# A change to a kernel

A Trainium2 kernel in Tile. Each change is traced through the code before it is run; then its result is given, and at the end why.

## The inputs

From the reference program:

~~~python
D_MODEL = 2048
BATCH = 1
SEQ = 256
DEPTH = 2
N_EVEN = (DEPTH + 1) // 2
N_ODD = DEPTH // 2
A_HEADS = 8
A_DK = 128
A_DV = 128
A_QK = A_HEADS * A_DK
A_WIDTH = A_HEADS * A_DV
B_HEADS = 8
B_DK = 128
B_DV = 128
B_QK = B_HEADS * B_DK
B_WIDTH = B_HEADS * B_DV
CONV_K = 4
CHUNK = 64
EVEN_IN = 2 * A_QK + 2 * A_WIDTH + 2 * B_QK + 2 * B_WIDTH + 2 * B_HEADS
EVEN_OUT = A_WIDTH + B_WIDTH
C_HEADS = 16
C_GROUPS = 4
C_HPG = C_HEADS // C_GROUPS
C_DK = 128
C_DV = 128
C_Q = C_HEADS * C_DK
C_KV = C_GROUPS * C_DK
CMP_LEN = 32
CMP_STRIDE = 16
SEL_BLOCK = 64
N_SEL = 8
WINDOW = 512
Q_BLOCK = 128
SEL_Q_BLOCK = 64
SEL_FORCE = 1e4
ODD_IN = C_Q + 6 * C_KV + 3 * C_HEADS
ODD_OUT = C_HEADS * C_DV
D_FF = -(-8 * D_MODEL // (3 * 256)) * 256
NORM_EPS = 1e-6
NEG_INF = -1e30
kernel_name = 'hybrid_hgrn2_gdn_nsa_sandwich'
_drawn_inputs = setup_inputs
def setup_inputs(seed: int = 0) -> dict:
    key = jax.random.key(seed)
    ks = jax.random.split(key, 20)
    f32 = jnp.float32
    nrm = lambda k, shape: jax.random.normal(k, shape, f32)
    w = lambda k, shape, fan_in: nrm(k, shape) * fan_in ** -0.5
    dt = jnp.exp(jax.random.uniform(ks[6], (N_EVEN, B_HEADS), f32, np.log(1e-3), np.log(1e-1)))
    return {
        'x': nrm(ks[0], (BATCH, SEQ, D_MODEL)),
        'norm_g': 1.0 + 0.05 * nrm(ks[1], (DEPTH, 4, D_MODEL)),
        'ab_w_in': w(ks[2], (N_EVEN, D_MODEL, EVEN_IN), D_MODEL),
        'hgrn_lb_logits': 0.5 * nrm(ks[3], (N_EVEN, A_QK)),
        'gdn_conv_w': w(ks[4], (N_EVEN, CONV_K, 2 * B_QK + B_WIDTH), CONV_K),
        'gdn_a_log': jnp.log(jax.random.uniform(ks[5], (N_EVEN, B_HEADS), f32, 1.0, 16.0)),
        'gdn_dt_bias': dt + jnp.log(-jnp.expm1(-dt)),
        'hgrn_norm_g': 1.0 + 0.05 * nrm(ks[7], (N_EVEN, A_DV)),
        'gdn_norm_g': 1.0 + 0.05 * nrm(ks[8], (N_EVEN, B_DV)),
        'ab_w_out': w(ks[9], (N_EVEN, EVEN_OUT, D_MODEL), EVEN_OUT),
        'nsa_w_in': w(ks[10], (N_ODD, D_MODEL, ODD_IN), D_MODEL),
        'nsa_cmp_pos': 0.1 * nrm(ks[11], (N_ODD, 2, CMP_LEN, C_DK)),
        'nsa_cmp_w1': w(ks[12], (N_ODD, 2, CMP_LEN * C_DK, C_DK), CMP_LEN * C_DK),
        'nsa_cmp_w2': w(ks[13], (N_ODD, 2, C_DK, C_DK), C_DK),
        'nsa_w_out': w(ks[14], (N_ODD, ODD_OUT, D_MODEL), ODD_OUT),
        'ffn_w_gu': w(ks[15], (DEPTH, D_MODEL, 2 * D_FF), D_MODEL),
        'ffn_w_down': w(ks[16], (DEPTH, D_FF, D_MODEL), D_FF),
    }
def setup_inputs(seed=0):
    import zlib
    import numpy as np
    out = dict(_drawn_inputs(seed))
    spreads = {}
    factors = {}
    for name, (base, spread) in spreads.items():
        noise = np.random.default_rng([zlib.crc32(name.encode()), seed]).standard_normal(out[name].shape)
        drawn = base * np.exp(spread * noise) if base else spread * noise
        out[name] = __import__('jax').numpy.asarray(drawn.astype(out[name].dtype))
    for name, factor in factors.items():
        out[name] = (out[name] * factor).astype(out[name].dtype)
    return out
~~~

## The kernel

This version passes the check below. Parts that the changes do not touch are left out, as marked.

~~~python
import math
from contextlib import ExitStack
import numpy as np
import concourse.bass as bass
import concourse.tile as tile
from concourse import mybir
F32 = mybir.dt.float32
F32R = mybir.dt.float32r
I32 = mybir.dt.int32
U8 = mybir.dt.uint8
AF = mybir.ActivationFunctionType
OP = mybir.AluOpType
PSUM = bass.MemoryType.PSUM
DRAM = bass.MemoryType.DRAM
TABLES = {AF.Exp: "natural_log_exp_and_others", AF.Ln: "natural_log_exp_and_others",
          AF.Silu: "silu_and_others", AF.Sigmoid: "sigmoid_and_others"}
P = 128
T = 256
NT = T // P
D = 2048
DT = D // P
H = 8
D_FF = 5632
FT = D_FF // P
F_CUTS = (0, 15, 30, 44)
EPS = 1e-6
KC = 8
GRP = 4
# ... lines 29 to 35 stand in the diff
CH = KC * P
BIG = 1e30
NC_HEADS = 16
G = 4
HPG = 4
CMP_LEN = 32
CMP_STRIDE = 16
NCMP = (T - CMP_LEN) // CMP_STRIDE + 1
QSCALE = P ** -0.5
K0 = [0, 1, 2, 3, 8, 9, 10, 11, 12, 13, 4, 5, 14, 15, 6, 7]
LEVELS = (1, 2, 4, 8, 16, 32, 64)
C_ID, C_ONES, C_UC, C_UP, C_SF = range(5)
N_CONST = 5
B = 32
SMALL = [m for m in LEVELS if m < B]
class Clock:
    def __init__(self):
        self.at = dict(tensor=0.0, scalar=0.0, vector=0.0, gpsimd=0.0, sync=0.0)
        self.seen = {}
        self.chain = None
    @staticmethod
    def latency(a, b):
        if a == b == "tensor":
            return 0.0
        if a == "sync":
# ... lines 61 to 63 left out
    def span(ap):
        row = ap.ap[0][0]
        lo = ap.offset % row
        return lo, lo + 1 + sum((n - 1) * s for s, n in ap.ap[1:])
# ... lines 68 to 80 left out
    def wait(self, t):
# ... lines 82 to 90 left out
class Timed:
# ... lines 92 to 94 left out
    def enter(self, op, a, kw):
        if op == "dma_start":
            x, load = (kw["out"], True) if kw["out"].space != DRAM else (kw["in_"], False)
# ... lines 98 to 102 left out
        aps = list(enumerate(a)) + list(kw.items())
# ... lines 104 to 106 left out
        if self.name == "tensor":
            passes = 2 if op == "transpose" else 1 if kw["rhs"].dtype == F32R else 4
# ... lines 109 to 113 left out
    def __getattr__(self, op):
        f = getattr(self.engine, op)
        def timed(*a, **kw):
            self.enter(op, a, kw)
            return f(*a, **kw)
# ... lines 119 to 126 left out
class Weights:
    def __init__(self, nc, raw_pool, hi_pool, lo_pool):
# ... lines 129 to 131 left out
        self.raw, self.there, self.parts = {}, {}, {}
        self.loaded = self.split = self.used = self.live = self.held = 0
    def add(self, src):
        kn, c = src.shape[1], src.shape[2]
        step = max(1, min(kn, CH // 2 // c, KC // 2))
        for k in range(0, kn, step):
            self.items.append((len(self.loads), k, min(step, kn - k), k + step >= kn))
        self.loads.append(src)
    def _load(self):
        src = self.loads[self.loaded]
        n = src.shape[1] * src.shape[2]
        raw = self.raw_pool.tile([P, CH], F32, name="raw", tag="raw")
        self.nc.sync.dma_start(out=raw[:, :n], in_=src.rearrange("p k c -> p (k c)"))
        self.raw[self.loaded], self.there[self.loaded] = raw, self.nc.clock.at["sync"] + 2.0
        self.loaded += 1
        self.live += 1
    def top_up(self, limit=NRAW):
        while self.loaded < len(self.loads) and self.live < limit:
            self._load()
    def _split(self):
        nc, i = self.nc, self.split
        ld, k, kn, last = self.items[i]
        while self.loaded <= ld:
            self._load()
        c = self.loads[ld].shape[2]
        w = self.raw[ld][:, k * c:(k + kn) * c]
# ... lines 158 to 163 left out
        if last:
            del self.raw[ld]
# ... lines 166 to 168 left out
    def prepare(self, n):
        while self.split < min(self.used + n, len(self.items)) and self.held < NSPLIT:
# ... lines 171 to 174 left out
    def take(self):
        i = self.used
        while self.split <= i:
# ... lines 178 to 186 left out
def trunk(tc, I, out, depth=2, parts=("mix", "ffn")):
    clock = Clock()
    nc = TimedCore(tc.nc, clock)
    with ExitStack() as ctx:
        def pool(name, bufs, **kw):
            return ctx.enter_context(tc.tile_pool(name=name, bufs=bufs, **kw))
# ... lines 193 to 201 left out
        S = {}
        def start(gens, steps):
            gens.append(Chain(clock, steps))
        def advance(gens, n, always=False):
            slack = SLACK if gens is soon else SLACK_Q
            for g in gens[:n]:
                if always:
                    clock.wait(g.ready - slack)
# ... lines 210 to 214 left out
        def flush(*lists):
            for gens in lists:
                while gens:
                    advance(gens, len(gens) if gens is soon else 3, always=True)
        def pause(n):
            for _ in range(n):
                yield
        def later(n, steps):
            yield from pause(n)
            yield from steps
# ... lines 225 to 227 left out
        def grab(tag):
            while held[tag] >= 2:
# ... lines 230 to 233 left out
        def ps_tile():
            while live[0] >= 4:
# ... lines 236 to 238 left out
            if len(freed) > 3:
                clock.wait(freed.pop(0))
# ... lines 241 to 259 left out
        def room(n):
            while True:
# ... lines 262 to 268 left out
        def products(src, xs, done, extra=False):
            kt, m = src.shape[1], src.shape[2]
            KH = KC // 2
            for k0 in range(0, kt, KC):
                W.add(src[:, k0:min(k0 + KC, kt)])
            def run():
                if extra:
                    ps = px([P, 2 * T])
                    spare.add(id(ps))
                else:
                    ps = ps_tile()
                for k0 in range(0, kt, KH):
                    ws = W.take()
                    for i, (wh, wl) in enumerate(ws):
                        k = k0 + i
                        x = xs(k)
                        first, last = k == 0, k == kt - 1
                        if done:
                            nc.tensor.matmul(ps[:m], lhsT=wh, rhs=x, start=first, stop=False)
                            nc.tensor.matmul(ps[:m, T:], lhsT=wl, rhs=x[:, :T], start=False, stop=last)
                        else:
                            for w, xx in ((wh, x[:, :T]), (wh, x[:, T:]), (wl, x[:, :T])):
                                nc.tensor.matmul(ps[:, :T], lhsT=w, rhs=xx, start=first and w is wh and xx.offset == x.offset,
                                                 stop=last and w is wl)
                        if i == len(ws) - 1:
                            W.free()
                            if done or not last:
                                W.prepare(LOOK if done else NSPLIT)
                        tick()
                if done:
                    start(soon, done(ps))
                else:
                    S["last"] = ps
            plan.append(run)
        def group(src, xs, done, lead=1):
            kt = src.shape[1]
            k0, step = 0, CH // (GRP * P)
            while k0 < kt:
                kn = min(step, kt - k0) if W.loads else 1
                W.add(src[:, k0:k0 + kn])
                k0 += kn
            def run():
                pss = []
                for ks in (range(lead), *([k] for k in range(lead, kt))):
                    ws = [(k, xs(k), *W.take()[0]) for k in ks]
                    for j in range(GRP):
                        b = slice(j * P, (j + 1) * P)
                        if j == len(pss):
                            pss.append(ps_tile())
                        for k, x, wh, wl in ws:
                            nc.tensor.matmul(pss[j], lhsT=wh[:, b], rhs=x, start=k == 0, stop=False)
                            nc.tensor.matmul(pss[j][:, T:], lhsT=wl[:, b], rhs=x[:, :T], start=False, stop=k == kt - 1)
                        if lead > 1 and k < lead:
                            tick()
                    for _ in ks:
                        W.free()
                    W.prepare(LOOK)
                    tick()
# ... lines 327 to 337 stand in the diff
                    nc.gpsimd.tensor_copy(w[:, :, 0], x)
                    yield
                    nc.gpsimd.tensor_sub(w[:, :, 1], x, w[:, :, 0].bitcast(F32))
# ... lines 341 to 346 stand in the diff
                ps = px([P, 2 * T])
                spare.add(id(ps))
                while S["split"] < len(S["nw"]):
                    advance(queue, 3, always=True)
                for k in range(kt):
                    w = S["nw"][2 * k // kt][:, k % (kt // 2)]
                    nc.tensor.matmul(ps[:2 * m], lhsT=w.rearrange("p a m -> p (a m)"), rhs=xs(k),
                                     start=k == 0, stop=k == kt - 1)
                    W.prepare(LOOK)
                    tick()
                start(soon, done(ps))
            plan.append(run)
        def products_nat(src, xs, done):
            kt, w = src.shape[1], src.shape[2]
            for k0 in range(0, kt, CH // w):
                W.add(src[:, k0:k0 + CH // w])
            step = CH // 2 // w
            def run():
                pss = [ps_tile() for _ in range(NT)]
                for k0 in range(0, kt, step):
                    ws = W.take()
                    for i, (wh, wl) in enumerate(ws):
                        k = k0 + i
                        x = xs(k)
                        for t in range(NT):
# ... lines 372 to 381 left out
        h = big.tile([P, DT, T], F32, name="h")
        ng = cst.tile([P, 8, DT], F32, name="ng")
# ... lines 384 to 386 left out
        def load_inputs():
# ... lines 388 to 392 left out
            nc.sync.dma_start(out=ng, in_=I["ng"])
            for k in range(0, DT, 2):
                nc.sync.dma_start(out=h[:, k:k + 2], in_=I["x"][:, k:k + 2])
                W.top_up(1 + k // 2)
            nc.sync.dma_start(out=cm, in_=I["cm"])
# ... lines 398 to 403 left out
        def act(out, in_, func, **kw):
            use_table(func)
            nc.scalar.activation(out, in_, func, **kw)
# ... lines 407 to 415 left out
        def split(x, src, scale=None):
# ... lines 417 to 425 left out
        def rsqrt(y, src, scale, tag):
# ... lines 427 to 431 left out
            nc.vector.tensor_scalar(v, src, scale, EPS, op0=OP.mult, op1=OP.add)
            nc.vector.scalar_tensor_tensor(t, v, -0.5, y, op0=OP.mult, op1=OP.mult)
            nc.vector.tensor_mul(t, t, y)
            nc.vector.scalar_tensor_tensor(y, t, 1.5, y, op0=OP.add, op1=OP.mult)
        class Sum:
# ... lines 437 to 440 left out
            def add(self, src, eng=nc.gpsimd):
                if self.n == 0:
                    nc.scalar.activation(self.acc, src, AF.Square)
                else:
                    sq = ev.tile([P, T], F32, name="sq", tag="sq")
                    nc.scalar.activation(sq, src, AF.Square)
                    if self.n == DT - 1:
                        self.last = sq
                    else:
                        eng.tensor_add(self.acc, self.acc, sq)
                self.n += 1
# ... lines 452 to 454 left out
                                     start=first and t == 0, stop=not first and t == NT - 1)
            def rows(self, p, rc):
                for t in range(NT):
                    nc.tensor.matmul(p[:, t * P:(t + 1) * P], lhsT=rc[:, t:t + 1].to_broadcast([P, P]), rhs=ident,
                                     start=True, stop=True)
            def rstd(self):
                p = px([P, 2 * T])
                self.columns(p, self.acc, True)
                self.columns(p, self.last, False)
                rc = ev.tile([P, NT], F32, name="rc", tag="rc")
                yield
                rsqrt(rc, p[:, T:T + NT], 1.0 / D, "n")
                yield
                yield
                self.rows(p, rc)
                self.r = rc, p[:, :T]
        class Operand:
            def __init__(self, j):
                self.xs = big.tile([P, DT, 2 * T], F32R, name="xs", tag="xs")
                self.sum, self.n, self.m, self.j, self.r = Sum(), 0, 0, j, None
            def __call__(self, k):
                while self.n < min(k + AHEAD, DT):
                    n = self.n
                    if n == 0:
# ... lines 479 to 485 stand in the diff
                    if n == 0 and "m" in S:
                        nc.scalar.copy(S["m"][2], S["m"][1])
# ... lines 488 to 494 stand in the diff
                        soon[-1].ready = clock.at["gpsimd"]
                return self.xs[:, k]
            def rstd(self):
                yield
                yield from self.sum.rstd()
                rc, p = self.sum.r
                r = ev.tile([P, T], F32, name="rn", tag="rn", bufs=1)
                nc.scalar.copy(r, p)
                self.r = rc, r
        def scaled(k):
            if "m" in S:
                m, p, r = S["m"]
                if k < 3:
                    nc.vector.tensor_mul(m[:, k], m[:, k], p)
                else:
                    nc.gpsimd.tensor_mul(m[:, k], m[:, k], r)
        def residual(k):
            if "m" in S:
                nc.vector.tensor_add(h[:, k], h[:, k], S["m"][0][:, k])
        def X(k):
            return S["x"](k)
        def ready():
            while S["x"].r is None:
                yield
# ... lines 519 to 527 left out
        def end_of_sum(j, first):
            flush(queue, soon)
            s, ps, n = S["ms"], S.pop("last"), DT - 1
# ... lines 531 to 545 left out
            ps_free(ps)
            s.rows(p, rc)
            warm(junk, WARM[2])
            S["m"] = S["mt"], p[:, :T], ev.tile([P, T], F32, name="rn", tag="rn", bufs=1)
        def start_sum():
            S["mt"] = big.tile([P, DT, T], F32, name="m", tag="m")
            S["ms"] = Sum()
        def m_done(n, j, first=True, last=True):
            def steps(ps):
                m = S["mt"][:, n]
                if first:
                    evac(ps, m)
                else:
                    t = ev.tile([P, T], F32, name="t", tag="t", bufs=1)
                    evac(ps, t)
                    nc.gpsimd.tensor_add(m, m, t)
                if last:
                    yield
                    S["ms"].add(m)
                    nc.gpsimd.tensor_scalar(m, m, ng[:, j, n:n + 1], None, op0=OP.mult)
                yield
            return steps
        def out_proj(wide, src, j):
            call(start_sum)
            OS = lambda k: S["os"](k)
# ... lines 571 to 577 stand in the diff
            call(end_of_sum, j, True)
        def ffn(layer):
            gu, dn = I[f"gu{layer}"], I[f"dn{layer}"]
            A = lambda k: S["act"][:, k]
            def new_act():
                flush(soon)
                S["act"] = S["idle"] = big.tile([P, DT, 2 * T], F32R, name="os", tag="os")
            def gate_done(f):
                def steps(ps):
                    yield from ready()
                    r = row()
                    yield from grab("g")
                    g = S["g", f] = ev.tile([P, T], F32, name="g", tag="g")
                    evac(ps, g, r)
                    yield
                    act(g, g, AF.Silu)
                    yield
                return steps
            def up_done(f, dst):
                def steps(ps):
                    yield from ready()
                    r = row()
                    yield from grab("u")
                    u = ev.tile([P, T], F32, name="u", tag="u")
                    evac(ps, u, r)
                    yield
                    nc.gpsimd.tensor_mul(u, u, S.pop(("g", f)))
                    drop("g")
                    yield
                    split(S["act"][:, dst], u)
                    drop("u")
                    yield
                return steps
            call(new_operand, 4 * layer + 2)
            for c in range(len(F_CUTS) - 1):
                f0, f1 = F_CUTS[c], F_CUTS[c + 1]
                call(new_act)
                f = f0
                if c == 0:
                    group(I[f"gug{layer}"], X, [gate_done(0), up_done(0, 0), gate_done(1), up_done(1, 1)])
                    f = 2
                for f in range(f, f1):
                    products(gu[f], X, gate_done(f), extra=f == 2)
                    products(gu[FT + f], X, up_done(f, f - f0))
# ... lines 622 to 631 stand in the diff
            call(end_of_sum, 4 * layer + 3, False)
        def four(ap):
            return ap[:, None, :].to_broadcast([P, 4, P])
        def head_norm(on, dst, g):
            mx = S["mx"]
            ss = mx.tile([P, 4], F32, name="ss", tag="ss", bufs=2)
            rs = mx.tile([P, 4], F32, name="rs", tag="rs", bufs=2)
            for i in range(4):
                junk = ev.tile([P, T], F32, name="sq", tag="sq")
                nc.scalar.activation(junk[:, :P], on[:, i], AF.Square, accum_out=ss[:, i:i + 1])
            yield
            rsqrt(rs, ss, 1.0 / P, "h")
            yield
            yield
            for i in range(4):
                nc.vector.tensor_scalar(on[:, i], on[:, i], rs[:, i:i + 1], None, op0=OP.mult)
            yield
            yield
            pt = px([P, 4, P])
            for i in range(4):
                nc.tensor.transpose(pt[:, i], on[:, i], ident)
            nc.vector.tensor_scalar(dst, pt.rearrange("p (h t) c -> p h (t c)", t=NT), g, None, op0=OP.mult)
            yield
        def four_b(ap):
            return ap[:, None, :].to_broadcast([P, 4, B])
        DIAGONAL = [slice(b, b + B) for b in range(0, P, B)]
        def blocks(m):
            return [(slice(b, b + m), slice(b + m, b + 2 * m)) for b in range(0, P, 2 * m)]
        def open_pool(name):
            S["mctx"] = ExitStack()
            S["mx"] = S["mctx"].enter_context(tc.tile_pool(name=name, bufs=1))
        def close_pool():
            S.pop("mctx").close()
        def even_mixer():
            w = I["w0"]
            E = {}
            def setup():
                open_pool("mx0")
                new_operand(0)
                mx = S["mx"]
                E["ar"] = big.tile([P, DT, T], F32, name="ar", tag="m")
                os = E["os"] = S["idle"] = big.tile([P, DT, 2 * T], F32R, name="os", tag="os")
                def operand(k):
                    if ("os", K0[k]) not in E:
                        flush(queue, soon)
                    return os[:, K0[k]]
                S["os"] = operand
                E["small"] = small = mx.tile([P, 64], F32, name="small")
                nc.gpsimd.dma_start(out=small[:, 0:16], in_=I["hd"])
                nc.gpsimd.dma_start(out=small[:, 16:18], in_=I["gn"])
                nc.gpsimd.dma_start(out=small[:, 18:26], in_=I["lb"])
# ... lines 683 to 689 stand in the diff
                return S["mx"].tile(shape, F32, name="w2", tag="w2", bufs=4)
            def scalars(ps):
                mx, small = S["mx"], E["small"]
                yield from ready()
                masks = E["ar"][:, 0, :(len(SMALL) + 1) * B].rearrange("p (a c) -> p a c", c=B).bitcast(I32)
                nc.gpsimd.dma_start(out=masks, in_=I["mk"])
                nc.gpsimd.tensor_copy(mk, masks[:, 1:])
                nc.gpsimd.tensor_copy(idb, masks[:, 0])
                yield from grab("u")
                ba = ev.tile([P, T], F32, name="u", tag="u")
                evac(ps, ba[:32], row(), m=32)
                yield
                E["lb"], E["oml"] = lb, oml = small[:, 26:34], small[:, 34:42]
                e1 = small[:, 42:50]
                nc.vector.tensor_sub(lb, small[:, 18:26], small[:, 18:26])
                act(lb, lb, AF.Exp)
                nc.vector.reciprocal(e1, lb)
                nc.vector.tensor_mul(lb, lb, e1)
                nc.vector.tensor_sub(lb, lb, lb)
                nc.vector.tensor_scalar(oml, lb, -1.0, 1.0, op0=OP.mult, op1=OP.add)
                yield
                yield
                pt = px([P, 4, P])
                for t in range(NT):
# ... lines 714 to 724 left out
                nc.vector.tensor_scalar(beta, beta, 1.0, None, op0=OP.add)
# ... lines 726 to 741 left out
                yield from pause(6)
# ... lines 743 to 755 left out
            def gdn_done(p, hh, j, n):
                def steps(ps):
# ... lines 758 to 761 left out
                    yield from ready()
                    yield from grab("g")
# ... lines 764 to 771 left out
                    for a in range(3):
                        nc.vector.scalar_tensor_tensor(y, z[:, a:a + T], cw[:, c, a:a + 1], y,
                                                       op0=OP.mult, op1=OP.add)
# ... lines 775 to 778 left out
            def gdn_mix(p):
# ... lines 780 to 782 left out
                while E.get("busy") or "scalars" not in E:
# ... lines 784 to 851 left out
                yield from pause(5)
# ... lines 853 to 911 left out
                for hh in range(2):
                    b = 2 * hh + 1
                    nc.vector.scalar_tensor_tensor(vn[:, b], py[:, b - 1], ea[:, 1, heads[hh]:heads[hh] + 1], vn[:, b],
                                                   op0=OP.mult, op1=OP.add)
# ... lines 916 to 930 left out
                for hh in range(2):
                    b = 2 * hh + 1
                    nc.vector.scalar_tensor_tensor(on[:, b], pr[:, b - 1], rq[:, hh, 1:2], on[:, b],
                                                   op0=OP.mult, op1=OP.add)
                yield
                yield from finish(on, H + heads[0], E["small"][:, 17:18], "busy")
# ... lines 937 to 953 left out
            def hgrn_mix(p):
# ... lines 955 to 959 left out
                for hh in range(2):
                    hd = heads[hh]
                    nc.vector.tensor_scalar(f[:, hh], f[:, hh], oml[:, hd:hd + 1], lb[:, hd:hd + 1],
                                            op0=OP.mult, op1=OP.add)
                act(l, f, AF.Ln)
                nc.vector.tensor_scalar(f, f, -1.0, 1.0, op0=OP.mult, op1=OP.add)
# ... lines 966 to 1031 left out
                yield from finish(on, heads[0], E["small"][:, 16:17])
            def finish(on, h0, g, flag=None):
                if h0 < H:
                    o = E["vi"][:, :, h0 * P:(h0 + 2) * P]
                else:
                    o = S["mx"].tile([P, 2, T], F32, name="oT", tag="oT", bufs=2)
                yield from head_norm(on, o, g)
                E[flag] = False
                E["o", h0] = o
            def gate_done(h0, i):
                def steps(ps):
                    if i == 0:
                        while E.get("gs", 0) >= 2:
# ... lines 1045 to 1047 left out
                    while ("gs", h0) not in E:
# ... lines 1049 to 1054 left out
                    while ("o", h0) not in E:
# ... lines 1056 to 1066 left out
            group(I["wg0"], X, [gdn_done(0, hh, j, (40, 32)[j] + hh) for hh in range(2) for j in range(2)])
            products_narrow(DT, 16, X, scalars)
            def gdn_proj(p):
                for hh in range(2):
                    for j, blk in enumerate((40, 32, 48)):
                        n = blk + 2 * p + hh
                        if p > 0 or j == 2:
                            products(w[n], X, gdn_done(p, hh, j, n), extra=p + hh == 0)
            def hgrn_proj(p):
                for hh in range(2):
                    for j, blk in ((1, 8), (0, 0)):
                        products(w[blk + 2 * p + hh], X, hgrn_done(p, hh, j))
            def gates(h0):
                n0 = 24 + h0 if h0 < H else 56 + h0 - H
                for i in range(2):
                    products(w[n0 + i], X, gate_done(h0, i))
            def values(b):
                products_nat(I["wi"][b], X, v_done(b))
            for what in "G0 V0 H0 G1 g8 H1 g0 G2 V1 H2 G3 H3 g10 g2 g12 g4 g14 g6".split():
                dict(G=gdn_proj, V=values, H=hgrn_proj, g=gates)[what[0]](int(what[1:]))
            out_proj(I["wog0"], I["wo0"], 1)
            call(close_pool)
        def odd_mixer():
            w = I["w1"]
            E = {}
            SEG = ((0, 128), (128, 144), (144, 272), (272, 288), (288, 544), (544, 800))
            def setup():
                open_pool("mx1")
                new_operand(4)
                mx = S["mx"]
                ar = big.tile([P, DT, T], F32, name="ar", tag="m")
                E["vs"] = ar[:, 0:8].rearrange("p (a t b) c -> p a t (b c)", a=2, t=NT)
                E["bias"] = ar[:, 8:16].rearrange("p (i b) c -> p i (b c)", i=2)
                tmp = big.tile([P, 2 * DT, T], F32, name="tmp", tag="os")
                E["kc"] = tmp[:, 0:8].rearrange("p (a g) t -> p a g t", a=2)
# ... lines 1102 to 1112 stand in the diff
                E["rq"] = mx.tile([P, T], F32, name="rq")
# ... lines 1114 to 1120 stand in the diff
                def steps(ps):
                    yield from ready()
                    evac(ps, E["kc"][:, a, g], row())
                    E["c", a] = E["c", a] + 1
                return steps
            def load_compress(i):
                nc.gpsimd.dma_start(out=E["cw"][i % 4], in_=I["cw1"][i // 4][:, i % 4 * KC:(i % 4 + 1) * KC])
            def compress():
                sm, hid = E["sm"], E["hid"]
                yield from ready()
                for i in range(4):
                    load_compress(i)
                    yield from pause(8)
                for a in range(2):
                    while E["c", a] < G:
                        yield
                    ph = px([P, 2 * T])
                    hv = ph[:, 0:G * NCMP].rearrange("p (g j) -> p g j", g=G)
                    for half in range(2):
                        c0 = 1 + CMP_LEN * a + 16 * half
                        nc.vector.tensor_add(E["kp"][:, half].rearrange("p g (b s) -> p (g b) s", s=16),
                                             E["kc"][:, a].rearrange("p g (b s) -> p (g b) s", s=16),
                                             sm[:, None, c0:c0 + 16].to_broadcast([P, G * 16, 16]))
                        yield
                    for i in range(4):
# ... lines 1146 to 1156 left out
                    yield from second(a, ph)
            def second(a, ph):
                hid, w2, kcmp, vcmp = E["hid"], E["w2"], E["kcmp"], E["vcmp"]
                if a == 0:
                    kv = ph[:, 64:64 + G * NCMP]
                    nc.tensor.matmul(kv, lhsT=w2[:, 0], rhs=hid[:, 0], start=True, stop=True)
                    nc.vector.tensor_copy(kcmp[:, :, 0:NCMP], kv.rearrange("p (g j) -> p g j", g=G))
                else:
                    pv = px([P, G, P])
                    for g in range(G):
                        nc.tensor.matmul(pv[:NCMP, g], lhsT=hid[:, 1, g], rhs=w2[:, 1], start=True, stop=True)
                    nc.scalar.copy(vcmp[:NCMP], pv[:NCMP])
                yield
            def gl_done(ps):
                gt = E["gt"]
                yield from ready()
                nc.vector.tensor_scalar(E["rq"], row(), QSCALE, None, op0=OP.mult)
                yield from grab("u")
# ... lines 1175 to 1188 left out
                nc.vector.tensor_scalar(gt[:, :, 1], gt[:, :, 1], E["sm"][:, 0:1], None, op0=OP.mult)
# ... lines 1190 to 1198 left out
            def start_heads():
                flush(soon, queue)
                os = E["os"] = S["idle"] = big.tile([P, DT, 2 * T], F32R, name="os", tag="os")
# ... lines 1202 to 1206 left out
            def ks_done(g):
                def steps(ps):
                    kk = E["kk", g] = S["mx"].tile([P, 528], F32, name="kk", tag="kk", bufs=2)
                    yield from grab("u")
# ... lines 1211 to 1235 left out
            def attend(g, pair):
# ... lines 1237 to 1242 left out
                def bias_of(i):
                    b = E["bias"][:, i, 0:800]
                    nc.gpsimd.tensor_scalar(b, E["ds"].rearrange("p a b -> p (a b)"),
# ... lines 1246 to 1255 left out
                def head(i):
                    bias = bias_of(i)
                    yield from after(q[:, i], kk[:, 0:528])
                    yield from room(2)
# ... lines 1260 to 1263 left out
                    for j, (c0, c1) in enumerate(SEG):
                        src = p0[:, c0:c1] if j < 4 else p1[:, c0 - 288:c1 - 288]
                        nc.vector.tensor_tensor_reduce(out=sc[:, c0:c1], in0=src, in1=bias[:, c0:c1], scale=1.0,
                                                       scalar=-3e38, op0=OP.add, op1=OP.max,
# ... lines 1268 to 1282 left out
                    yield from room(2)
                    pa, pb = px([P, 4, P]), px([P, 4, P])
                    for j, c in enumerate((0, 416, 144, 544)):
                        nc.tensor.transpose(pa[:, j], sc[:, c:c + P], ident)
                    for j, c in enumerate((288, 672)):
                        nc.tensor.transpose(pb[:, j], sc[:, c:c + P], ident)
                    for j, c in enumerate((128, 272)):
                        nc.tensor.transpose(pb[:16, 2 + j], sc[:, c:c + 16], ident)
                    nc.scalar.copy(pt0[:, :, i], pa.rearrange("p (a t) c -> p a (t c)", a=2))
                    nc.vector.tensor_copy(pt1[:, :, i], pb[:, 0:2])
                    nc.vector.tensor_copy(ptc[:, i], pb[:16, 2:4].rearrange("p t c -> p (t c)"))
                    yield
                yield from head(0)
                while ("two", g, pair) not in E:
                    yield
                yield from head(1)
                yield from room(1)
                po = px([P, 2, T])
                e = slice(g * P, (g + 1) * P)
                for a in range(2):
                    nc.tensor.matmul(po, lhsT=vs[:, a, 0, e], rhs=pt0[:, a], start=a == 0, stop=False)
                yield
                nc.tensor.matmul(po, lhsT=vcmp[:NCMP, g], rhs=ptc[:NCMP], start=False, stop=False)
                for a in range(2):
                    nc.tensor.matmul(po[:, :, P:], lhsT=vs[:, a, 1, e], rhs=pt1[:, a], start=False, stop=a == 1)
                yield
                split(os[:, h0:h0 + 2], po)
# ... lines 1310 to 1318 stand in the diff
            for g in range(G):
                products(w[24 + g], X, ks_done(g))
                products(w[32 + g], X, kw_done(g))
                for pair in range(2):
                    for i in range(2):
                        products(w[HPG * g + 2 * pair + i], X, q_done(g, pair, i))
            out_proj(I["wog1"], I["wo1"], 5)
            call(close_pool)
        def write_out():
            m, p, r = S["m"]
            nc.scalar.copy(r, p)
            def some(eng, row, k0, k1):
                eng.tensor_mul(m[:, k0:k1], m[:, k0:k1], row[:, None, :].to_broadcast([P, k1 - k0, T]))
                eng.tensor_add(h[:, k0:k1], h[:, k0:k1], m[:, k0:k1])
                nc.sync.dma_start(out=out[:, k0:k1], in_=h[:, k0:k1])
            for i in range(6):
                some(nc.vector, p, 2 * i, min(2 * i + 2, DT - 5))
                if i < 5:
                    some(nc.gpsimd, r, DT - 5 + i, DT - 4 + i)
        for layer in range(depth):
            if "mix" in parts:
                even_mixer() if layer % 2 == 0 else odd_mixer()
            if "ffn" in parts:
                ffn(layer)
        call(write_out)
# ... lines 1344 to 1378 left out
def layout(x, norm_g, ab_w_in, hgrn_lb_logits, gdn_conv_w, gdn_a_log, gdn_dt_bias, hgrn_norm_g,
# ... lines 1380 to 1382 left out
    a["x"] = np.ascontiguousarray(x[0].T.reshape(DT, P, T).transpose(1, 0, 2))
    a["ng"] = np.ascontiguousarray(norm_g.reshape(8, DT, P).transpose(2, 0, 1))
# ... lines 1385 to 1388 left out
    a["wba"] = _wide(w0[:, 8192:8208], 16)[0]
    a["wg0"] = _wide(np.concatenate([w0[:, c:c + P] for c in (5120, 4096, 5248, 4224)], 1), 512)[0]
    a["wog0"] = np.ascontiguousarray(_wide(ab_w_out[0][:, :GRP * P], GRP * P)[0][:, K0])
# ... lines 1392 to 1399 left out
    a["wgl"] = _wide(w1[:, 5120:5168], 48)[0]
    a["wg1"] = _wide(w1[:, 2048:2560], 512)[0]
    a["wog1"] = _wide(nsa_w_out[0][:, :GRP * P], GRP * P)[0]
    a["wo1"] = _tiles(nsa_w_out[0])
    a["cw1"] = np.ascontiguousarray(nsa_cmp_w1[0].reshape(2, CMP_LEN, P, P).transpose(0, 2, 1, 3))
    a["cw2"] = np.ascontiguousarray(nsa_cmp_w2[0].transpose(1, 0, 2))
    i = np.arange(P)
    a["sm"] = np.ascontiguousarray(np.concatenate(
        [(i >= CMP_LEN - 1).astype(np.float32)[:, None], nsa_cmp_pos[0].transpose(2, 0, 1).reshape(P, 2 * CMP_LEN)], 1))
    a["ds"] = _distances()
    for l in range(2):
        a[f"gu{l}"] = _tiles(ffn_w_gu[l])
        a[f"dn{l}"] = _tiles(ffn_w_down[l])
        a[f"gug{l}"] = _wide(np.concatenate([ffn_w_gu[l][:, c:c + P] for c in (0, D_FF, P, D_FF + P)], 1), GRP * P)[0]
        a[f"dng{l}"] = _wide(ffn_w_down[l][:, :GRP * P], GRP * P)[0]
    return a
def kernel(**inputs):
    import concourse.bacc as bacc
    from concourse.bass_utils import run_bass_kernel_spmd
# ... lines 1419 to 1422 left out
    out = nc.dram_tensor("out_h", (P, DT, T), F32, kind="ExternalOutput").ap()
# ... lines 1424 to 1428 left out
~~~

## The check

Each version is built for the chip and then run in the instruction-level simulator with its race detector on. The run must end, and the outputs must be finite and agree with the reference within bounds. A version can fail by a data race, a semaphore race, a deadlock, NaN or inf, wrong values, a read of memory that it has not written, or a refusal by the build. The simulator fills memory that was never written with NaN and refuses most reads of bytes that still belong to an earlier tile. Tile gives a tile its slot at its first write; tiles of one tag take their slots in the order in which the code first writes them, while other ready work may be reordered; a deadlock over slots is found when the kernel is built.

## Change 1, to the kernel above

~~~diff
--- before.py
+++ after.py
@@ -29,7 +29,8 @@
 NRAW = 4
 NSPLIT = 9
 LOOK = 6
-AHEAD, MA, RA = 2, 2, 2
+DV = 2
+AHEAD, MA, RA = 2, 3, 3
 WARM = (1, 4, 10, 6)
 SLACK = 0.0
 SLACK_Q = -0.4
@@ -327,11 +328,13 @@
                 for j, ps in enumerate(pss):
                     start(soon, later(2 * j, done[j](ps)))
             plan.append(run)
-        def narrow_weights(src, raw, **kw):
+        def narrow_weights(src, raw, wait, **kw):
             kt, m = src.shape[1], src.shape[2]
             ws = S["nw"] = [S["mx"].tile([P, kt // 2, 2, m], F32R, name="nw", bufs=2, **kw) for _ in range(2)]
-            nc.gpsimd.dma_start(out=raw, in_=src)
             def steps():
+                if wait:
+                    yield from pause(wait)
+                    nc.gpsimd.dma_start(out=raw, in_=src)
                 yield from pause(8)
                 for i, w in enumerate(ws):
                     x = raw[:, i * kt // 2:(i + 1) * kt // 2]
@@ -341,6 +344,8 @@
                     S["split"] = i + 1
                     yield
             S["split"] = 0
+            if not wait:
+                nc.gpsimd.dma_start(out=raw, in_=src)
             start(queue, steps())
         def products_narrow(kt, m, xs, done):
             def run():
@@ -479,7 +484,7 @@
                         scaled(0)
                         residual(0)
                         self.m = self.a = 1
-                    while self.m < min(n + (MA if self.m < 3 else 5), DT):
+                    while self.m < min(n + (MA if self.m < 3 or n == 0 else 5), DT):
                         scaled(self.m)
                         self.m += 1
                     split(self.xs[:, n], h[:, n], ng[:, self.j, n:n + 1])
@@ -488,7 +493,7 @@
                     while self.a < min(n + RA, DT):
                         residual(self.a)
                         self.a += 1
-                    self.sum.add(h[:, n])
+                    self.sum.add(h[:, n], nc.vector if n < DV and "m" in S else nc.gpsimd)
                     self.n += 1
                     if self.n == DT:
                         start(soon, self.rstd())
@@ -571,7 +576,7 @@
             group(wide, OS, [m_done(n, j) for n in range(GRP)], lead=3)
             for n in range(GRP, DT):
                 if n < DT - 1:
-                    products(src[n], OS, m_done(n, j))
+                    products(src[n], OS, m_done(n, j), extra=n == GRP)
                 else:
                     call(use_table, AF.Ln)
                     products(src[n], OS, None)
@@ -622,10 +627,10 @@
                 if c == 0:
                     call(start_sum)
                 mk_done = lambda n: m_done(n, 4 * layer + 3, c == 0, f1 == FT)
-                group(I[f"dng{layer}"][:, f0:f1], A, [mk_done(n) for n in range(GRP)])
+                group(I[f"dng{layer}"][:, f0:f1], A, [mk_done(n) for n in range(GRP)], lead=3)
                 for n in range(GRP, DT):
                     if f1 < FT or n < DT - 1:
-                        products(dn[n][:, f0:f1], A, mk_done(n))
+                        products(dn[n][:, f0:f1], A, mk_done(n), extra=n == GRP)
                     else:
                         call(use_table, AF.Ln)
                         products(dn[n][:, f0:f1], A, None)
@@ -683,7 +688,7 @@
                 E["cw"] = mx.tile([P, 24, 4], F32, name="cw")
                 nc.gpsimd.dma_start(out=E["cw"], in_=I["cw"])
                 E["vi"] = mx.tile([P, NT, H * P], F32, name="vi")
-                narrow_weights(I["wba"], E["ar"][:, DT - 1].rearrange("p (k m) -> p k m", m=16), tag="oT")
+                narrow_weights(I["wba"], E["ar"][:, DT - 1].rearrange("p (k m) -> p k m", m=16), 0, tag="oT")
             def view(i):
                 return E["ar"][:, 2 * i:2 * i + 2].rearrange("p a (b c) -> p (a b) c", b=2)
             def w2tile(shape):
@@ -1102,11 +1107,11 @@
                 E["kp"] = tmp[:, 8:16].rearrange("p (i g) t -> p i g t", i=2)
                 E["cw"] = [tmp[:, k:k + 4].rearrange("p a (b c) -> p (a b) c", c=P) for k in range(16, 32, 4)]
                 E["ds"] = mx.tile([P, 2, 400], F32, name="ds")
-                nc.gpsimd.dma_start(out=E["ds"], in_=I["ds"])
+                nc.sync.dma_start(out=E["ds"], in_=I["ds"])
                 E["sm"] = mx.tile([P, 1 + 2 * CMP_LEN], F32, name="sm")
-                nc.gpsimd.dma_start(out=E["sm"], in_=I["sm"])
+                nc.sync.dma_start(out=E["sm"], in_=I["sm"])
                 E["w2"] = mx.tile([P, 2, P], F32, name="w2c")
-                nc.gpsimd.dma_start(out=E["w2"], in_=I["cw2"])
+                nc.sync.dma_start(out=E["w2"], in_=I["cw2"])
                 E["hid"] = mx.tile([P, 2, G, NCMP], F32, name="hid")
                 E["kcmp"] = mx.tile([P, G, 16], F32, name="kcmp")
                 E["vcmp"] = mx.tile([16, G, P], F32, name="vcmp")
@@ -1114,7 +1119,7 @@
                 E["gt"] = mx.tile([P, NC_HEADS, 6], F32, name="gt")
                 nc.gpsimd.memset(E["kcmp"], 0.0)
                 E["c", 0] = E["c", 1] = 0
-                narrow_weights(I["wgl"], tmp[:, 8:11].rearrange("p a c -> p (a c)").rearrange("p (k m) -> p k m", m=48),
+                narrow_weights(I["wgl"], tmp[:, 8:11].rearrange("p a c -> p (a c)").rearrange("p (k m) -> p k m", m=48), 16,
                                tag="pt0")
                 start(queue, compress())
             def c_done(a, g):
@@ -1310,9 +1315,9 @@
                 E["os", h0] = E["os", h0 + 1] = True
             call(setup)
             group(I["wg1"], X, [c_done(0, g) for g in range(G)])
-            products_narrow(DT, 48, X, gl_done)
             for g in range(G):
                 products(w[20 + g], X, c_done(1, g), extra=g == 0)
+            products_narrow(DT, 48, X, gl_done)
             for a in range(2):
                 products_nat(I["wv"][a], X, v_done(a))
             call(start_heads)
~~~

### Trace

1. Hunks in order.
- Constants: new `DV = 2`; `MA` and `RA` go from 2 to 3.
- `narrow_weights`: new `wait`; a nonzero value moves the DMA into `raw` inside `steps()`, after `pause(wait)`.
- `Operand.__call__`: the lookahead of `scaled` at `n == 0`; `sum.add` uses `nc.vector` for `n < DV`. Touches `m` (tag "m"), `h`, PSUM row `p`, tile `r` (tag "rn").
- `out_proj` and `ffn`: `extra=n == GRP` takes PSUM through `px`; the down `group` gets `lead=3`.
- Even `setup`: `wait` 0.
- Odd `setup`: loads of `ds`, `sm`, `w2` move to `nc.sync`; `wait` 16 with `raw = tmp[:, 8:11]`.
- Odd plan: `products_narrow(DT, 48, X, gl_done)` moves behind the four `c_done(1, g)` products.

2. Is `r` read before `nc.scalar.copy(S["m"][2], S["m"][1])` writes it? At `n = 0`, `scaled(0)` and `residual(0)` run and `m = 1`. The bound is `min(0 + 3, 16) = 3` for every `m`, because of `or n == 0`. So `scaled(1)` and `scaled(2)` run, both with `k < 3`, on `nc.vector` from `p`. The copy into `r` follows. At `n = 1`, `m = 3` and the bound is 6, so `scaled(3..5)` read `r` on GpSimd after the copy. The added clause `or n == 0` closes this. GpSimd only reads `r` in SBUF.

3. Does `residual(a)` come after `scaled(a)` and before `split` of `h[:, a]`?
- `n = 0`: residuals 1 and 2, with `m = 3`.
- `n = 1`: residual 3, with `m = 6`.
- `n = 7`: `a` reaches 10, `m = 12`.
- `n = 11`: `m` reaches 16.
- `n = 13`: `a` reaches 16.

At every trip `a <= m`, and `h[:, n]` has been updated earlier than its `split`. Each index is handled once.

4. `sum.add` with `nc.vector`: at `n = 0` the engine is unused (`activation` into `acc`). At `n = 1` it is `tensor_add(acc, acc, sq)` on VectorE, on the operands that GpSimd handled before, so both are SBUF. From `n = 2` GpSimd continues on `acc`, and Tile tracks that read after write.

5. `lead=3` in the down group: `kt` is 15, 15 and 14, and `step = 1024 // 512 = 2`. In `add`, `min(kn, 512 // 512, 4) = 1`, so there is one item per `k`. The first `ks = range(3)` takes three items, within `NSPLIT = 9`, and frees three. For each `j`, `k = 0` carries `start=True` over the whole `pss[j]`, and the matmuls for `k = 1, 2` accumulate. `stop` comes at `k == kt - 1`. `A(0..2)` reads `S["act"][:, 0:3]`, the first three `up_done` results of the cut, written many products earlier. The tail reads `A(kt-1)` two ticks sooner: the lead part ticks at `j` only if `k < lead`, and with `k = 2` it ticks four times plus one, against three before. Corrected: the tail comes two ticks later, which gives the last `split` more steps.

6. `extra=n == GRP`: the product after a group of four takes a fifth PSUM tile from `px` and records it in `spare`. The bodies of `px`, `ps_free` and `evac` are left out, so the bank count cannot be formed. The matmul flags in `products` do not depend on `extra`.

7. Loads on `nc.sync`: `ds`, `sm` and `w2` are plain copies into `F32` tiles. The Trainium skill, "DMA: Bandwidth & Descriptors", allows plain copies from SP and ties casts to GpSimd. `sm` is built float32 and `cw2` comes from a float32 input. `_distances` is left out. The three tiles open the fresh pool "mx1", whose space follows the release of "mx0", all of whose uses are traced earlier.

8. The delayed load. `raw` is `tmp[:, 8:11]`, 768 floats a partition, and `E["kp"] = tmp[:, 8:16]` covers the same bytes: `kp[:, 0]` is rows 8 to 11. Counting queue steps of `steps()`: 16 yields, then the DMA; 8 more yields; step 25 copies half 0 (`k` 0 to 7, floats 0 to 383), step 26 subtracts, step 27 copies half 1 (floats 384 to 767), step 28 subtracts. Before the change these were steps 9 to 12.

9. Can `compress` write `kp` before `raw` is read? It passes `ready()`, then four `load_compress` with `pause(8)` each, 32 steps, then `while E["c", a] < G`, then `tensor_add(E["kp"][:, half] ...)`. `narrow_weights` calls `start(queue, steps())` before `start(queue, compress())`, so the split chain stands first. `advance` walks `gens[:n]` from the front. `ready()` holds until `rstd` ends, which starts only at `self.n == DT`, near `k = 14` of the first group. The first `kp` write therefore needs about 14 ticks plus the `rstd` steps plus 32 steps, against 28 for the split. The gating by `g.ready` and the body of `tick` are left out. The pauses issue no instruction, and the four GpSimd operations are small. The barrier `while S["split"] < len(S["nw"])` now comes after four more products, 4 x 16 = 64 ticks after the group's 16, so it no longer forces the order. The step count carries it, with a margin above 16 steps.

10. First write of `tmp` (tag "os"). It was the DMA at `setup`; now it is the DMA at step 17, or `load_compress(0)`, or `evac` into `kc`. The previous "os" tile, the last `S["act"]`, has its down-projection reads traced before `setup`. `end_of_sum` calls `warm(junk, ...)`, whose body and use of `S["idle"]` are left out. The next "os" tile is created in `start_heads` behind `flush(soon, queue)`. The order of first writes within the tag holds. The `nw` tiles (tag "pt0", `bufs=2`) are written at steps 25 and 27 and read by `products_narrow`, which still precedes `start_heads` and every `attend`.

11. Moved `gl_done`: it writes `E["rq"]` and `gt`. `c_done` reads neither `rq` nor `gt`. In the printed lines, `compress` and `second` read `sm`, `kc`, `kp`, `hid` and `w2`. The readers of `rq` and `gt` in the heads come after the `flush` in `start_heads`. `v_done` is left out; it now follows `products_narrow` directly. The `px` tile of `products_narrow` may now be live together with `ph` of `compress` and the four-limited `ps_tile` tiles. The product with `extra=g == 0` finished three products earlier, so the sum is near 4 + 1 + 1 + `pv`, 7 of 8 banks.

12. Weighing. No printed line shows a fault. The riskiest new access is the delayed read of `tmp[:, 8:11]`, which aliases `kp`. It is closed by `yield from ready()` and the four `pause(8)` in `compress`, which exceed the 28 steps of the split chain standing first in the queue. The next risk is PSUM slot pressure from the new `extra` tiles, decided in lines left out. The forecast is a pass.

Verdict before the run: it passes the check (chance of passing: 80 in 100).

### Result

The version passed the check.

## Why change 1 passed

A near version read memory that it had not written, or went out of bounds:

~~~text
RuntimeError: Attempt to read data for sbuf tensor rn_7376 (id: 1142) accessed memory that's potentially conflicting with
  - rn_485 (line 501, 
~~~

From that version to this one (the hunks that bear on the fault; 9 others are left out):

~~~diff
--- before.py
+++ after.py
@@ -30,5 +30,6 @@
 NSPLIT = 9
 LOOK = 6
-AHEAD, MA, RA = 3, 4, 4
+DV = 2
+AHEAD, MA, RA = 2, 3, 3
 WARM = (1, 4, 10, 6)
 SLACK = 0.0
@@ -480,5 +485,5 @@
                         residual(0)
                         self.m = self.a = 1
-                    while self.m < min(n + (MA if self.m < 3 else 5), DT):
+                    while self.m < min(n + (MA if self.m < 3 or n == 0 else 5), DT):
                         scaled(self.m)
                         self.m += 1
~~~

The exposed place is the lookahead in `Operand.__call__`. `scaled(k)` reads the PSUM row `p` for `k < 3` and the "rn" tile `r` from `k = 3` on. `end_of_sum` creates `r` without writing it. Its first write is `nc.scalar.copy(S["m"][2], S["m"][1])`, which stands after the `scaled` loop of trip `n = 0`. The rule comes from the code and the message: with the copy standing after it, that loop must stop at `m = 3` or earlier when `n == 0`.

In the near version, `MA = 4` gave the bound `min(0 + 4, 16) = 4`. At `m = 3` the other branch gave 5. So `scaled(3)` and `scaled(4)` read `r` on GpSimd before the copy, while the single slot (`bufs=1`) still held an earlier "rn" tile. This matches the message, a read of `rn_7376` conflicting with `rn_485`. The message does not name the reading instruction; `scaled(3)` is the likely one.

This version has `MA = 3` and `or n == 0`. Both are needed. With `MA = 3` alone, `m = 3` would switch the bound to 5; with the clause alone and `MA = 4`, `scaled(3)` would still come first (neither run). In the original kernel, `MA = 2` stopped the loop at `m = 2`.

On a chip. No chip run of this version is shown, and a pass in the simulator leaves that open.

The trace in hindsight. The forecast was right. Step 2 decided it, though it credited `or n == 0` alone and `MA` at most 3 is equally needed; step 12 ranked the `kp` alias as riskier.

The counts of step 3 hold. Step 5 first says "two ticks sooner", which is false; its correction, "two ticks later", holds: five ticks against three. Step 11 is wrong in one detail: the printed lines of `compress` write `kp` and do not read it. Neither slip bears on the result.

Steps 6, 7, 9, 10 and 11 rested on left-out lines (`px`, `_distances`, `tick`, `warm`, `v_done`); step 11's "7 of 8 banks" was a guess. The pass settles PSUM slot pressure and the `raw`/`kp` order for this build only.

To carry over. When a lookahead constant in a software-pipelined loop is raised, run the first trip by hand and check that no index reached there reads a tile whose first write stands later in that trip, including where the bound switches to another branch mid-loop.
